# A change to a kernel

A Trainium2 kernel in raw Bass. Each change is traced through the code before it is run; then its result is given, and at the end why.

## The inputs

From the reference program:

~~~python
D_MODEL = 1024
BATCH = 1
SEQ = 512
DEPTH = 1
D_MIX = D_MODEL
D_HGRN = D_MIX // 2
HGRN_HEAD_DIM = 128
HGRN_HEADS = D_HGRN // HGRN_HEAD_DIM
HGRN_CHUNK = 64
D_ATTN = D_MIX - D_HGRN
ATTN_HEAD_DIM = 64
ATTN_HEADS = D_ATTN // ATTN_HEAD_DIM
DILATED_PATTERNS = ((128, 1), (512, 4), (2048, 16))
D_IN_PROJ = 4 * D_HGRN + 3 * D_ATTN
N_EXPERTS = 32
TOP_K = 4
D_EXPERT = D_MODEL
SWIGLU_ALPHA = 1.702
SWIGLU_LIMIT = 7.0
MOE_BLOCK = 128
NORM_EPS = 1e-6
kernel_name = 'hymba_hgrn2_dilated_moe_block'
_drawn_inputs = setup_inputs
def setup_inputs(seed: int = 0) -> dict:
    key = jax.random.key(seed)
    ks = jax.random.split(key, 16)
    f32 = jnp.float32
    nrm = lambda k, shape, scale: jax.random.normal(k, shape, f32) * scale
    return {
        'x': jax.random.normal(ks[0], (BATCH, SEQ, D_MODEL), f32),
        'norm1_g': 1.0 + nrm(ks[1], (DEPTH, D_MODEL), 0.02),
        'w_in': nrm(ks[2], (DEPTH, D_MODEL, D_IN_PROJ), D_MODEL ** -0.5),
        'hgrn_lb_logits': nrm(ks[3], (DEPTH + 1, D_HGRN), 0.5),
        'hgrn_norm_g': 1.0 + nrm(ks[4], (DEPTH, D_HGRN), 0.02),
        'attn_norm_g': 1.0 + nrm(ks[5], (DEPTH, D_ATTN), 0.02),
        'w_out': nrm(ks[6], (DEPTH, D_MIX, D_MODEL), D_MIX ** -0.5),
        'norm2_g': 1.0 + nrm(ks[7], (DEPTH, D_MODEL), 0.02),
        'router_w': nrm(ks[8], (DEPTH, D_MODEL, N_EXPERTS), D_MODEL ** -0.5),
        'router_b': nrm(ks[9], (DEPTH, N_EXPERTS), 0.01),
        'w_up': nrm(ks[10], (DEPTH, N_EXPERTS, D_MODEL, 2 * D_EXPERT), D_MODEL ** -0.5),
        'b_up': nrm(ks[11], (DEPTH, N_EXPERTS, 2 * D_EXPERT), 0.01),
        'w_down': nrm(ks[12], (DEPTH, N_EXPERTS, D_EXPERT, D_MODEL), D_EXPERT ** -0.5),
        'b_down': nrm(ks[13], (DEPTH, N_EXPERTS, D_MODEL), 0.01),
        'final_norm_g': 1.0 + nrm(ks[14], (D_MODEL,), 0.02),
    }
def setup_inputs(seed=0):
    import zlib
    import numpy as np
    out = dict(_drawn_inputs(seed))
    spreads = {}
    factors = {'hgrn_norm_g': 3.163, 'b_up': 8.0, 'b_down': 8.0, 'final_norm_g': 2.872}
    for name, (base, spread) in spreads.items():
        noise = np.random.default_rng([zlib.crc32(name.encode()), seed]).standard_normal(out[name].shape)
        drawn = base * np.exp(spread * noise) if base else spread * noise
        out[name] = __import__('jax').numpy.asarray(drawn.astype(out[name].dtype))
    for name, factor in factors.items():
        out[name] = (out[name] * factor).astype(out[name].dtype)
    return out
~~~

## The kernel

This version passes the check below. Parts that the changes do not touch are left out, as marked.

~~~python
import math
from contextlib import ExitStack
import numpy as np
import concourse.bass as bass
from concourse import mybir
F32 = mybir.dt.float32
F32R = mybir.dt.float32r
BF16 = mybir.dt.bfloat16
I32 = mybir.dt.int32
ALU = mybir.AluOpType
ACT = mybir.ActivationFunctionType
AX = mybir.AxisListType
P = 128
SEQ = 512
TT = SEQ // P
D = 1024
DK = D // P
# ... lines 18 to 23 left out
NE = 32
TOPK = 4
# ... lines 26 to 35 left out
UPC = DK
DNC = DK // 2
NC = UPC + DNC
LARGES = (NE - 4) // 2
STEP = P // 4
BIG, LESS = 3, 2
BLK = BIG * STEP
BIAS_ROWS = 3 * NE
QUARTER = D // 4
PEELED = 28
AFTER = PEELED
# ... lines 47 to 52 stand in the diff
    cols = {}
    cols["ident"] = (p == f) * 1.0
    cols["ones"] = np.ones((P, P))
    cols["before"] = (p < f) * 1.0
    cols["iota"] = np.broadcast_to(f, (P, P)) * 1.0
    blocks = []
    for delta in range(TT - 1, -1, -1):
        d = P * delta + p - f
        count = np.zeros((P, P))
        for window, dil in PATTERNS:
            count += (d >= 0) & (d % dil == 0) & (d // dil <= window // dil)
        blocks.append(np.where(count > 0, np.log(np.maximum(count, 1)) * DH ** 0.5, NEG))
    cols["pairs"] = np.concatenate(blocks, 1)
    cols["chunk_causal"] = ((p // CH == f // CH) & (p <= f)) * 1.0
    cols["chunk_go"] = np.broadcast_to((np.arange(SEQ) % CH != 0)[None, :], (P, SEQ)) * 1.0
# ... lines 68 to 79 stand in the diff
        at += a.shape[1]
    return np.concatenate(list(cols.values()), 1).astype(np.float32), where
def hybrid_moe_block(nc, x, norm1_g, w_in, lb_logits, hgrn_g, attn_g, w_out, norm2_g, router_w,
                     router_b, w_up, b_up, w_down, b_down, final_g, consts, out, where):
# ... lines 84 to 87 left out
    acc_dram = nc.dram_tensor("expert_rows", (SEQ + P, D), F32, kind="Internal").ap()
    normed_dram = nc.dram_tensor("normed_rows", (SEQ + P, D), F32, kind="Internal").ap()
    ctx = ExitStack()
    with ctx:
        sems = {}
        def S(name):
            if name not in sems:
                sems[name] = ctx.enter_context(nc.semaphore(name))
            return sems[name]
        top = [16512]
        def at(name, shape, dt=F32):
            size = int(np.prod(shape[1:])) * (2 if dt is BF16 else 4)
# ... lines 100 to 106 stand in the diff
            a, b = where[name]
            return C[:, a:b]
        ident, ones = cst("ident"), cst("ones")
        bias_up = at("bias_up_parts", [BIAS_ROWS, NF], BF16)
        bias_down = at("bias_down_parts", [BIAS_ROWS, D], BF16)
        pos_t = at("pos_t", [P, TT, NE + 2])
        vals_t = at("vals_t", [P, TT, NE + 2, 2])
        row_t = at("row_t", [P, NE + 2], I32)
        row_f = at("row_f", [P, NE + 2])
        row_s = at("row_twice", [P, NE + 2])
        gate_t = at("gate_t", [P, BIG, NE + 2])
        block_off = at("block_off", [P, MAXX])
        small = at("small", [P, 336])
        CNT = at("counts_i", [P, 2 * MAXX + 8], I32)
        rb_rows = at("rb_rows", [P, NE])
        shared = top[0]
        def over(name, shape, offset, dt=F32):
            return nc.alloc_sbuf_tensor_at(name, shape, dt, offset=offset)
        X = at("x_rows", [P, TT, D])
        ht0 = top[0]
        HT = at("h_T", [P, DK, SEQ])
# ... lines 128 to 173 left out
        H2 = over("h2_rows", [P, TT, D], v0 + 16384)
# ... lines 175 to 181 left out
        LG = over("router_work", [P, 8, TT * NE], oa0)
# ... lines 183 to 190 left out
        XQ = over("gathered_quarters", [P, BIG, QUARTER], xg0)
        xq = over("x_slots_turned", [P, BIG, DK, STEP], xg0 + 4096)
        xs = over("x_slots", [P, DK, BLK], xg0 + 4096)
        LN = over("lin", [P, BIG * 256], xg0 + 7168)
        GL = over("glu", [P, BIG, 256], xg0 + 7168)
        SG = over("sig", [P, BIG * 256], xg0 + 10240)
        As = over("a_slots", [P, BIG, 2 * DNC, STEP], xg0 + 13312)
        As_last = over("a_slots_last", [P, LESS, 2 * DNC, STEP], xg0 + 4096)
        SELT_last = over("token_sel_last", [P, SEQ], xg0, F32R)
        YP = over("y_parts", [P, 2, D], oa0, F32R)
        Y = over("y_rows", [P, D], oa0 + 4096)
        top[0] = hg0 + 49152
        sel0 = top[0]
        SEL = at("slot_sel", [P, TT, P])
        SEL1 = at("slot_sel_next", [P, TT, P])
        BSU = at("bias_sel_up", [BIAS_ROWS, STEP], BF16)
        BSD = at("bias_sel_down", [BIAS_ROWS, STEP], BF16)
        ID = at("expert_ids", [P, NE + 2], I32)
        ES = at("bias_row_at", [P, NE + 1])
# ... lines 210 to 216 stand in the diff
        order_work = over("order_work", [P, 8 * NE], oa0 + 4096)
        TW = over("turn_work", [P, TOPK, TT, NE], oa0 + 4096)
# ... lines 219 to 225 stand in the diff
        items = over("item_work", [P, MAXX, NE], sel0)
        itw = over("block_work", [P, 2 * TT, NE], oa0 + 8192)
        XF = over("expert_sums", [P, TT, D], pair_at[OVER_PAIR])
        GF = over("final_g_rows", [P, D], pair_at[OVER_PAIR + 2])
        YF = over("final_out", [P, TT, D], pair_at[OVER_PAIR + 1])
        PS = ctx.enter_context(nc.psum_tensor("psum", [P, 8, 512], F32))
# ... lines 232 to 248 left out
        key_col, rank, is_small, place = (small[0:NE, 112 + n:113 + n] for n in range(4))
# ... lines 250 to 308 left out
        U = PS[:, 0:BIG, :]
        Yp = PS[:, 4:6, :]
        T = PS[:, 6:8, :].rearrange("p b (k m) -> p (b k) m", m=P)
        Tflat = PS[:, 6:8, :].rearrange("p b f -> p (b f)")
# ... lines 313 to 318 stand in the diff
        t_full, t_free = S("t_full"), S("t_free")
        xs_ready = S("xs_ready")
        sel_ready, idxg_ready = S("sel_ready"), S("idxg_ready")
        slot_ready, turns_ready = S("slot_ready"), S("turns_ready")
        gathered, acc_added, idxs_ready, y_ready = S("gathered"), S("acc_added"), S("idxs_ready"), S("y_ready")
# ... lines 324 to 350 left out
            return Chunks(0, 0, UPC + NC * (p - 1))
        def over_chunks(j):
            return FurtherChunks(j, NC, NC * NE)
# ... lines 354 to 364 stand in the diff
        HALVES = BIGS = NE // 2
        MOVED = HALVES - 1
        X0, ROWS, X1 = range(3)
# ... lines 368 to 375 left out
        def rows_before(p):
            return 1 + sum(groups(q) for q in range(2, p + 1))
        def d_of_chunk(row, k):
            return row[:, k:k + (P - 1) * DK + 1:DK]
        def quarter(j):
            return slice(j * STEP, (j + 1) * STEP)
        block = ctx.enter_context(nc.Block())
        @block.sync
        def _(sp):
# ... lines 385 to 387 left out
            sp.dma_start(C[:, 0:2 * P], consts[:, 0:2 * P]).then_inc(S("c_in"), 16)
            sp.dma_start(vec_rows[0:8, :], norm1_g.rearrange("o (k p) -> (o k) p", p=P)).then_inc(S("vec_in"), 16)
            sp.dma_start(vec_rows[8:16, :], lb_logits.rearrange("r (k p) -> (r k) p", p=P)).then_inc(S("vec_in"), 16)
            sp.dma_start(vec_rows[16:20, :], hgrn_g.rearrange("o (k p) -> (o k) p", p=P)).then_inc(S("vec_in"), 16)
            sp.dma_start(vec_rows[20:24, :], attn_g.rearrange("o (k p) -> (o k) p", p=P)).then_inc(S("vec_in"), 16)
# ... lines 393 to 399 stand in the diff
                if 3 <= c < 3 + TT + 1:
                    sp.dma_start(acc_dram[(c - 3) * P:(c - 2) * P, :], ZR[:, :]).then_inc(S("zeros_out"), 16)
# ... lines 402 to 419 left out
            def load_pair(q, n, m, e):
# ... lines 421 to 423 left out
                if kind == "up":
                    src = w_up[bass.ds(e, 1), c * P:(c + 2) * P, :].rearrange("e (p t) n -> p (e t n)", t=2)
                else:
                    src = w_down[bass.ds(e, 1), 2 * c * P:2 * (c + 2) * P, :].rearrange("e (p t) n -> p (e t n)", t=4)
                sp.dma_start(pair_raw[q.slot(m) // 2][:, :], src).then_inc(raw_landed[q.slot(m) // 2], 16)
            def step(q, e_up, e_down):
                for n in range(0, NC, 2):
# ... lines 431 to 436 stand in the diff
            full(sp, "oT", 3)
            sp.dma_start(G2[:, :], norm2_g.to_broadcast([P, D])).then_inc(S("g2_in"), 16)
            load_pair(SECOND, 0, 0, 1)
            norv = normed_dram[0:SEQ, :].rearrange("(t p) d -> p t d", p=P)
            for i in range(TT):
# ... lines 442 to 446 left out
                sp.dma_start(norv[:, i, :], H2[:, i, :]).then_inc(S(f"normed_out{i}"), 16)
# ... lines 448 to 451 left out
            def expert_at(n):
                return sp.value_load(ID[0:1, bass.ds(n, 1)], min_val=0, max_val=NE - 1)
            sp.wait_ge(ids_ready, 1)
            for p in range(2, PEELED):
                step(step_chunks(p), expert_at(p), expert_at(p - 1))
            for p in range(AFTER, NE):
                step(step_chunks(p), expert_at(p), expert_at(p - 1))
# ... lines 459 to 465 stand in the diff
                sp.dma_start(XF[:, i, :], accv[:, i, :]).then_inc(S(f"xf_in{i}"), 16)
            sp.wait_ge(S("blocks_known"), 1)
            nx = sp.value_load(CNT[0:1, 0:1], min_val=0, max_val=len(TURNS))
            sp.wait_ge(S("xf_added"), TT)
            for turn, (first, end) in enumerate(TURNS):
                with sp.If(nx > turn):
                    sp.wait_ge(S("items_ready"), 1)
                    with sp.Fori(first, end) as j:
                        ex = sp.value_load(CNT[0:1, bass.ds(j + MAXX, 1)], min_val=0, max_val=NE - 1)
# ... lines 475 to 484 left out
        def _(pool):
            pool.memset(warm[:, 0:1], 1.0).then_inc(S("warm"), 1)
            pool.memset(ZR[:, :], 0.0).then_inc(S("zero_rows"), 1)
            for m in range(4):
                n, k = m // 2, m % 2 * 2
                pool.wait_ge(S("w_out_high"), m + 1)
                pool.tensor_tensor(WOL[:, 1, n, k:k + 2, :], Wb[:, 1, n, k:k + 2, :], WOH[:, n, k:k + 2, :].bitcast(F32),
                                   ALU.subtract).then_inc(S("w_out_low"), 1)
            def gather(g, col):
                pool.sem_inc(S("rows_wanted"), 1)
                pool.tensor_copy(IDXG[0:BLK, 0:1], row_t[0:BLK, bass.ds(col, 1)]).then_inc(idxg_ready, 1)
                pool.wait_ge(idxg_ready, g + 1)
                pool.sem_inc(S("gathers_begun"), 1)
                pool.indirect_dma_start(XG[:, :], None, normed_dram, bass.IndirectOffsetOnAxis(IDXG[:, 0:1], 0),
                                        bounds_check=None, oob_is_err=False).then_inc(gathered, 16)
            def gather_quarters(p):
                pool.wait_ge(gathered, rows_before(p - 1) * 16)
                if p == 2:
                    pool.wait_ge(t_full, X1 + 1)
# ... lines 504 to 506 left out
                pool.tensor_copy(IDXQ[:, 0:groups(p)], row_q[:, 0:groups(p), bass.ds(expert_at(p), 1)].rearrange("p g o -> p (g o)")
                                 ).then_inc(S("idxq_ready"), 1)
                pool.wait_ge(S("idxq_ready"), p - 1)
                pool.sem_inc(S("gathers_begun"), 1)
                for g in range(groups(p)):
                    pool.indirect_dma_start(XQ[:, g, :], None, normed_dram.rearrange("r (j f) -> (r j) f", j=4),
# ... lines 513 to 525 stand in the diff
            for i in range(TT):
                pool.wait_ge(S(f"normed_out{i}"), 16)
            pool.wait_ge(t_free, ROWS + 1)
            pool.sem_inc(idxg_ready, 2)
            pool.indirect_dma_start(XG[:, :], None, normed_dram, bass.IndirectOffsetOnAxis(IDXG[:, 0:1], 0),
                                    bounds_check=None, oob_is_err=False).then_inc(gathered, 16)
# ... lines 532 to 535 left out
            gather_quarters(3)
            def moe_step(moved, ahead):
                if moved.n == BIG:
# ... lines 539 to 545 stand in the diff
                pool.wait_ge(S(f"xf_in{i}"), 16)
                pool.tensor_tensor(X[:, i, :], X[:, i, :], XF[:, i, :], ALU.add).then_inc(S("xf_added"), 1)
            pool.wait_ge(S("blocks_known"), 1)
# ... lines 549 to 570 left out
        def _(act):
# ... lines 572 to 582 left out
            act.activation(XN[:, 2, :], X[:, 2, :], ACT.Copy, scale=r1[:, 2:3]).then_inc(S("xn_third"), 1)
            def w_high(c):
# ... lines 585 to 591 left out
                act.activation(dst, WPR[:, c % 2, :, :], ACT.Copy).then_inc(S("w_in_high"), 1)
# ... lines 593 to 595 left out
            for k in range(DK):
                full(act, "hT", k)
                act.activation(HX[:, k, :], bank("hT", k), ACT.Copy, scale=g1c[:, k:k + 1]).then_inc(S("h_high"), 1)
# ... lines 599 to 606 left out
            for h in range(HH):
                w_high(8 + h)
                full(act, "q", h)
                act.activation(Q[:, h, :], bank("q", h), ACT.Copy).then_inc(free_sem("q", h), 1)
# ... lines 611 to 618 left out
            for j in range(4):
                full(act, "v", j)
                act.activation(V[:, j, :], bank("v", j), ACT.Copy).then_inc(free_sem("v", j), 1)
            def projected(h, j):
# ... lines 623 to 626 left out
                else:
                    buf = {"aq": AQ, "ak": AK, "av": AV}[g]
                    act.activation(buf[:, j, :], bank(g, j), ACT.Copy).then_inc(free_sem(g, j), 1)
# ... lines 630 to 647 left out
            for h in range(AH):
# ... lines 649 to 662 left out
                if h in W_OUT_AFTER:
# ... lines 664 to 671 left out
                    act.activation(WOH[:, n, k:k + 2, :], Wb[:, 1, n, k:k + 2, :], ACT.Copy).then_inc(S("w_out_high"), 1)
# ... lines 673 to 677 left out
            for j in range(4):
                full(act, "oT", j)
                act.activation(OTH[:, j, :], bank("oT", j), ACT.Copy, scale=agc[:, j:j + 1]).then_inc(S("attn_high"), 1)
            def silu(q, n, up_chunks_end):
# ... lines 682 to 684 left out
                lin, sig = (b[:, 0:n * 256].rearrange("p (m t f) -> p m t f", t=4, f=STEP) for b in (LN, SG))
                act.activation(lin, Uflat[:, 0:2 * n, :, :, 1], ACT.Copy, bias=1.0 / ALPHA, scale=1.0 / ALPHA).then_inc(lin_ready, 1)
                act.activation(sig, Uflat[:, 0:2 * n, :, :, 0], ACT.Silu, scale=ALPHA).then_inc(u_free, 1)
            def expert_at(n):
                return act.value_load(ID[0:1, bass.ds(n, 1)], min_val=0, max_val=NE - 1)
            def y_highs(n, column, banks, part):
                for j in range(4):
                    for g in range(n):
                        ins = act.activation(YP[quarter(g), part, j * 256:(j + 1) * 256], banks[quarter(j), g, :], ACT.Copy,
                                             scale=gate_t[quarter(j), g, bass.ds(column, 1)])
                    ins.then_inc(y_high, 1)
# ... lines 696 to 702 stand in the diff
                        ins = act.activation(Y[quarter(g), j * 256:(j + 1) * 256], Yp2[r, g, :], ACT.Copy,
                                             scale=gate_t[r, g, bass.ds(column, 1)])
                ins.then_inc(y_ready, 1)
            def outputs(q, down_chunks_end):
                if q.n == BIG:
                    y_rows(q.nth, expert_at(q.expert), down_chunks_end)
                else:
                    act.wait_ge(chunk_used, down_chunks_end)
                    if not isinstance(q.nth, int) or q.nth:
                        act.wait_ge(added, q.nth * MOVES)
                    y_highs(LESS, expert_at(q.expert), Yp2, 0)
            def bias_row(buf, row, done):
                act.activation(buf[:, :], ones[0:BIAS_ROWS, 0:STEP], ACT.Copy, scale=row).then_inc(done, 1)
            def of_expert(e):
                return cst("expert_row")[0:BIAS_ROWS, bass.ds(e, 1)]
            def of_place(n):
                return ES[0:BIAS_ROWS, bass.ds(n, 1)]
# ... lines 720 to 725 left out
            def router_half(i, n):
# ... lines 727 to 729 left out
                act.activation(H2T[:, i % 2, 4 * n:4 * n + 4, :], bank("h2T", i, n).rearrange("p (k m) -> p k m", m=P),
                               ACT.Copy).then_inc(free_sem("h2T", i, n), 1)
            full(act, "xa", 2 * TT - 1)
            act.wait_ge(S("c_rest"), 16)
            bias_row(BSU, of_expert(0), bsu_ready)
            for i in range(TT):
                for n in range(2):
                    freed(act, "x2", i, n)
                    c = slice(n * 512, (n + 1) * 512)
                    act.activation(H2[:, i, c], X[:, i, c], ACT.Square, accum_out=ss2[:, i, n:n + 1]).then_inc(S("ss2"), 1)
                    if i and n == 0:
                        router_half(i - 1, 1)
                act.wait_ge(S("mean_eps"), 5 + i)
                root(act, r2[:, i:i + 1], mean2[:, i:i + 1])
            router_half(TT - 1, 1)
# ... lines 745 to 754 stand in the diff
            silu(0, groups(0), FIRST.count(UPC))
            act.wait_ge(ids_ready, 1)
            moe_step(1, SECOND, None, groups(1))
            act.wait_ge(S("turn_gates"), 1)
            for p in range(2, PEELED):
                moe_step(p, step_chunks(p), Place(p - 2), groups(p))
            for p in range(AFTER, NE):
                moe_step(p, step_chunks(p), Place(p - 2), groups(p))
            act.wait_ge(chunk_used, END.count(1 - DNC))
# ... lines 764 to 770 stand in the diff
            nx = act.value_load(CNT[0:1, 0:1], min_val=0, max_val=len(TURNS))
            more = act.value_load(CNT[0:1, 1:2], min_val=0, max_val=MAXX)
            for turn, (first, end) in enumerate(TURNS):
                with act.If(nx > turn):
                    with act.Fori(first, end) as j:
                        act.wait_ge(S("items_ready"), 1)
                        ex = act.value_load(CNT[0:1, bass.ds(j + MAXX, 1)], min_val=0, max_val=NE - 1)
                        bias_row(BSU, of_expert(ex), bsu_ready)
                        bias_row(BSD, of_expert(ex), bsd_ready)
                        silu(j + NE, BIG, over_chunks(j).count(UPC))
                        act.wait_ge(chunk_used, over_chunks(j).count(NC))
                        act.wait_ge(added, (j + MOVED) * MOVES)
                        y_highs(BIG, 0, Yp2, 0)
# ... lines 784 to 791 left out
        def _(dve):
            link_count = [0]
            def link(ins):
                link_count[0] += 1
                ins.then_inc(S("dve_link"), 1)
                dve.wait_ge(S("dve_link"), link_count[0])
# ... lines 798 to 839 left out
            for k in range(DK):
                dve.wait_ge(S("h_high"), k + 1)
                dve.scalar_tensor_tensor(HL[:, k, :], bank("hT", k), g1c[:, k:k + 1], HX[:, k, :].bitcast(F32),
                                         ALU.mult, ALU.subtract).then_inc(free_sem("hT", k), 1)
# ... lines 844 to 847 left out
            dve.tensor_tensor(lbe[:, 4:8], lbc[:, 4:8], lbm, ALU.subtract).then_inc(S("lb_shifted"), 1)
# ... lines 849 to 890 left out
            def decays(h):
# ... lines 892 to 895 left out
                link(dve.tensor_tensor_scan(B[:, :], cst("chunk_go"), F[:, h, :], 0.0, ALU.mult, ALU.add))
# ... lines 897 to 899 left out
                dve.tensor_tensor(chunked(DE[:, :]), end, bc, ALU.subtract).then_inc(S("decays"), 1)
                dve.tensor_tensor(chunked(DD[:, :]), bc, mid, ALU.subtract).then_inc(S("decays"), 1)
# ... lines 902 to 910 left out
            dve.wait_ge(S("c_rest"), 16)
# ... lines 912 to 1024 left out
            for j in range(4):
                dve.wait_ge(S("attn_high"), j + 1)
                dve.scalar_tensor_tensor(OTL[:, j, :], bank("oT", j), agc[:, j:j + 1], OTH[:, j, :].bitcast(F32),
                                         ALU.mult, ALU.subtract).then_inc(free_sem("oT", j), 1)
# ... lines 1029 to 1049 left out
            def choose(t):
# ... lines 1051 to 1062 left out
                dve.scalar_tensor_tensor(LG[:, 2, tile], logit, fourth, LG[:, 4, tile], ALU.is_gt, ALU.add).then_inc(S("selected"), 1)
# ... lines 1064 to 1079 left out
                    normed(i)
            choose(TT - 1)
            normed(TT - 1)
# ... lines 1083 to 1090 stand in the diff
            link(dve.tensor_copy(counts, bank("pos")[:, TT * NE:TT * NE + NE]))
            def slot_values():
                link(dve.tensor_scalar(pos_t[:, :, 0:NE], lgv(5), -1.0, None, ALU.add))
                link(dve.tensor_tensor(vals_t[:, :, 0:NE, 0:1].rearrange("p t e o -> p t (e o)"), spread(cst("tok"), NE), pos_t[:, :, 0:NE], ALU.subtract))
            def gates():
                dve.wait_ge(S("lg_exp"), 1)
                link(dve.tensor_tensor(LG[:, 1, :], LG[:, 1, :], LG[:, 2, :], ALU.mult))
# ... lines 1098 to 1100 left out
            def order_experts():
                link(dve.scalar_tensor_tensor(key_row, counts, float(NE), cst("iota")[:, 0:NE], ALU.mult, ALU.subtract))
                link(dve.tensor_copy(twice[0:NE, :].rearrange("p (a e) -> p a e", a=4), ident[0:NE, 0:NE].unsqueeze(1).broadcast_to([NE, 4, NE])))
                link(dve.tensor_tensor(diag[0:NE, :], key_row[0:NE, :], ident[0:NE, 0:NE], ALU.mult))
                link(dve.tensor_reduce(key_col, diag[0:NE, :], AX.X, ALU.add))
# ... lines 1106 to 1113 stand in the diff
                link(dve.tensor_scalar(perm[0:NE, :], cst("iota")[0:NE, 0:NE + 1], place, None, ALU.is_equal))
                dve.tensor_scalar(diag[0:NE, :], ident[0:NE, 0:NE], is_small, None, ALU.mult).then_inc(order_ready, 1)
            def ordered():
# ... lines 1117 to 1120 left out
                dve.tensor_scalar(ID[:, 0:NE], Yflat[:, 0:NE], float(SEQ), None, ALU.add).then_inc(ids_ready, 1)
            last = small[:, 128:160]
            def further_blocks():
                ext, cnt = small[:, 96:128], small[:, 160:192]
                link(dve.scalar_tensor_tensor(cnt, cut_row[:, :], float(STEP), counts, ALU.mult, ALU.add))
                link(dve.tensor_scalar(ext, cnt, float(BLK), None, ALU.is_gt))
                for k in range(2, FURTHER + 1):
                    link(dve.scalar_tensor_tensor(ext, cnt, float(k * BLK), ext, ALU.is_gt, ALU.add))
                link(dve.tensor_tensor_scan(last, ones[:, 0:NE], ext, 0.0, ALU.mult, ALU.add))
                turns = ext[:, 0:len(TURNS)]
                link(dve.tensor_scalar(turns, cst("turn_from"), last[:, NE - 1:NE], None, ALU.is_lt))
                link(dve.tensor_reduce(cnt[:, 0:1], turns, AX.X, ALU.add))
                link(dve.tensor_tensor(turns, turns, cst("turn_size"), ALU.mult))
# ... lines 1134 to 1152 left out
            def block_values():
# ... lines 1154 to 1160 left out
                link(dve.tensor_tensor(vals_t[:, :, 0:NE, 0:1].rearrange("p t e o -> p t (e o)"), spread(cst("tok"), NE), place_of, ALU.subtract))
                dve.tensor_copy(CNT[:, MAXX:2 * MAXX], itf[:, :]).then_inc(S("items_ready"), 1)
            def make_sel(col, offset=None):
                for i in range(TT):
                    p_col = pos_t[:, i, bass.ds(col, 1)]
                    if offset is None:
                        ins = dve.tensor_scalar(SEL[:, i, :], cst("iota"), p_col, None, ALU.is_equal)
                    else:
                        ins = dve.tensor_scalar(SEL[:, i, :], cst("iota"), p_col, offset, ALU.subtract, ALU.is_equal)
                    ins.then_inc(sel_ready, 1)
            def gate_rows(src, cols):
                for g in range(BIG):
                    for j in range(4):
                        ins = dve.tensor_copy(gate_t[j * STEP:(j + 1) * STEP, g, cols], src[g * STEP:(g + 1) * STEP, :])
                return ins
            def slot_rows(use, col):
                dve.wait_ge(t_full, use + 1)
                dump = cst("dump_row")[:, 0:1]
                dve.tensor_tensor(row_f[:, bass.ds(col, 1)], Tflat[:, 0:1], dump, ALU.add)
                dve.tensor_tensor(row_t[:, bass.ds(col, 1)], Tflat[:, 0:1], dump, ALU.add).then_inc(slot_ready, 1)
# ... lines 1181 to 1187 stand in the diff
                link(dve.tensor_tensor_scan(LG[:, 4, :], cst("tile_go"), sel, 0.0, ALU.mult, ALU.add))
                link(dve.tensor_tensor(LG[:, 4, :], LG[:, 4, :], sel, ALU.mult))
                grid = TW.rearrange("p k t e -> p k (t e)")
                turn = cst("iota")[:, 1:1 + TOPK].unsqueeze(2).broadcast_to([P, TOPK, TT * NE])
                link(dve.tensor_tensor(grid, LG[:, 4, :].unsqueeze(1).broadcast_to([P, TOPK, TT * NE]), turn, ALU.is_equal))
                for n in range(2):
                    for k in range(TOPK):
                        dve.tensor_tensor(TB[:, k, :, :, n:n + 1].rearrange("p t e o -> p t (e o)"), TW[:, k, :, :],
                                          vals_t[:, :, 0:NE, n:n + 1].rearrange("p t e o -> p t (e o)"), ALU.mult)
                dve.tensor_tensor(TP.rearrange("p k t e -> p k (t e)"), grid, pos.unsqueeze(1).broadcast_to([P, TOPK, TT * NE]), ALU.mult
                                  ).then_inc(S("turn_values"), 1)
# ... lines 1199 to 1210 stand in the diff
                for g in range(LESS):
                    for half in range(2):
                        dve.tensor_scalar(row_s[quarter(2 * half + g), 0:NE], rows[quarter(g), 0:NE, 0], dump[quarter(g), :], None, ALU.add)
                for g in range(BIG):
                    for j in range(4):
                        ins = dve.tensor_scalar(row_q[quarter(j), g, :], rows[quarter(g), 0:NE, 0], 4.0,
                                                cst("dump_quarter")[quarter(g), j:j + 1], ALU.mult, ALU.add)
                ins.then_inc(S("quarter_rows"), 1)
                gate_rows(rows[:, 0:NE, 1], slice(0, NE)).then_inc(S("turn_gates"), 1)
                for t in range(TT):
                    ins = dve.tensor_scalar(tokens[:, t * P:(t + 1) * P], cst("iota"), float(t * P), None, ALU.add)
                link(ins)
            def x_rows(use, n):
                dve.wait_ge(t_full, use + 1)
                dve.tensor_copy(xs[:, :, 0:n * STEP], T[:, :, 0:n * STEP]).then_inc(t_free, 1)
            def x_turned(p, up_chunks_end):
                dve.wait_ge(gathered, rows_before(p) * 16)
                dve.wait_ge(chunk_used, up_chunks_end)
                n = groups(p)
# ... lines 1230 to 1244 left out
            def y_lows(q, n, column, banks, part):
                for j in range(4):
                    dve.wait_ge(y_high, q * 4 + (j + 1))
                    c = slice(j * 256, (j + 1) * 256)
                    for g in range(n):
                        low = YP[quarter(g), 1, c] if n == BIG else YP[quarter(LESS + g), part, c]
                        ins = dve.scalar_tensor_tensor(low, banks[quarter(j), g, :], gate_t[quarter(g), g, bass.ds(column, 1)],
                                                       YP[quarter(g), part, c].bitcast(F32), ALU.mult, ALU.subtract)
                    if j % 2:
                        ins.then_inc(y_low, 1)
            def token_sels(n, column, sel):
                rows, row = (slice(0, BLK), row_f) if n == BIG else (slice(0, P), row_s)
                dve.tensor_scalar(sel[rows, :], tokens[rows, :], row[rows, bass.ds(column, 1)], None, ALU.is_equal).then_inc(token_sel, 1)
# ... lines 1258 to 1264 left out
                    add_part(by_tile(m), banks[m % len(banks)]).then_inc(added, 1)
            def expert_at(n):
                return dve.value_load(ID[0:1, bass.ds(n, 1)], min_val=0, max_val=NE - 1)
# ... lines 1268 to 1274 stand in the diff
                        ins = dve.tensor_scalar(Y[quarter(g), j * 256:(j + 1) * 256], Yp2[r, g, :],
                                                gate_t[r, g, bass.ds(column, 1)], None, ALU.mult)
                ins.then_inc(y_ready, 1)
            def outputs(q, down_chunks_end, banks):
                if q.n == BIG:
                    y_rows(q.nth, expert_at(q.expert), down_chunks_end)
                else:
                    y_lows(q.nth, LESS, expert_at(q.expert), Yp2, 0)
                    add_moved(q.nth, banks)
            def moe_step(p, q, moved, before, n, n_next, also=()):
                if moved is not None:
                    outputs(moved, q.count(0), MOVE_BANKS)
                if before.n == LESS:
                    token_sels(LESS, expert_at(before.expert), SELT)
# ... lines 1289 to 1295 left out
                    blocks()
                dve.wait_ge(chunk_used, q.count(NC))
                a_rows(p, n, As)
# ... lines 1299 to 1309 stand in the diff
            turn_values()
            turn_sels()
            dve.wait_ge(chunk_used, FIRST.count(UPC))
            x_rows(X1, groups(1))
            turn_rows()
            swiglu(0, groups(0))
            a_rows(0, groups(0), As)
            moe_step(1, SECOND, None, Place(0), groups(1), groups(2))
            blocks_in = {2: (further_blocks, block_starts), 3: (block_offsets, block_values)}
            for p in range(2, PEELED):
                moe_step(p, step_chunks(p), Place(p - 2), Place(p - 1), groups(p), groups(p + 1), blocks_in.get(p, ()))
            for p in range(AFTER, NE):
                moe_step(p, step_chunks(p), Place(p - 2), Place(p - 1), groups(p), groups(p + 1) if p < NE - 1 else None)
# ... lines 1323 to 1325 left out
            last_column = expert_at(NE - 1)
            y_lows(HALVES - 2, LESS, expert_at(NE - 2), Yp2, 0)
            token_sels(LESS, last_column, SELT_last)
            y_lows(HALVES - 1, LESS, last_column, Yp_last, 1)
# ... lines 1330 to 1364 left out
        def _(pe):
# ... lines 1366 to 1393 left out
            def project(g, j):
                c = 4 * GORDER.index(g) + j
                rows = g in ("v", "av")
                pe.wait_ge(S("w_in_low"), c - j + 4 if rows else c + 1)
# ... lines 1398 to 1445 left out
            def hgrn_outputs(h):
# ... lines 1447 to 1450 left out
                for i in range(TT):
                    pe.matmul(o[:, i, :], A[:, b, i, :], V[:, i, h * P:(h + 1) * P], start=(i == 0), stop=False,
                              skip_group_check=True)
                for c in range(1, NCH):
                    r = slice(c % 4 * CH, (c % 4 + 1) * CH)
                    ins = pe.matmul(o[r, c // 4, :], QB[:, b, c * CH:(c + 1) * CH], ST[:, c, :], start=False, stop=(c == NCH - 1),
                                    skip_group_check=True)
# ... lines 1458 to 1577 left out
            def select(n, use, col):
                pe.wait_ge(sel_ready, n * TT + TT)
                pe.wait_ge(t_free, use)
# ... lines 1581 to 1583 left out
                ins.then_inc(t_full, 1)
            def next_rows():
                pe.wait_ge(sel_ready, 2 * TT)
                pe.wait_ge(t_free, ROWS)
                for i in range(TT):
                    ins = pe.matmul(Tflat[:, 0:2], SEL1[:, i, :], vals_t[:, i, 1:3, 0], start=(i == 0), stop=(i == TT - 1))
                ins.then_inc(t_full, 1)
# ... lines 1591 to 1603 left out
            def x_transposed(g, use, n):
                pe.wait_ge(gathered, g * 16)
                pe.wait_ge(t_free, use)
                pe.sem_inc(S("row_turns"), 1)
                rows = n * STEP
                for k in range(DK):
                    ins = pe.transpose(T[:, k, 0:rows], d_of_chunk(XG[0:rows, :], k), ident[0:rows, 0:rows])
                ins.then_inc(t_full, 1)
# ... lines 1612 to 1622 left out
            def up_chunk(q, c, n, turned=False):
                if c % 2 == 0:
                    pe.wait_ge(raw_landed[q.slot(c) // 2], q.landed(c))
                w = raw[q.slot(c)]
                for g in range(n):
                    slots = xq[:, g, c, :] if turned else xs[:, c, quarter(g)]
                    for j in range(4):
                        ins = pe.matmul(U[quarter(j), g, :], slots, up_columns(w, j), start=False, stop=(c == UPC - 1))
                ins.then_inc(chunk_used, 1)
            def down_bias(p, n, y_free, banks=Yp2):
# ... lines 1633 to 1636 left out
                for g in range(n):
                    for j in range(4):
                        pe.matmul(banks[quarter(j), g, :], BSD[:, :], bias_down[:, j * 256:(j + 1) * 256], start=(g % 2 == 0), stop=False,
                                  skip_group_check=True)
# ... lines 1641 to 1669 left out
            def moe_step(p, q, moved, n_before, n, n_next):
                up_bias(p, n)
                if p == 1:
                    pe.wait_ge(t_free, X1 + 1)
                else:
                    pe.wait_ge(xs_ready, p - 1)
                for c in range(UPC):
                    up_chunk(q, c, n, p > 1)
                    if moved is not None and moved.n == LESS and 3 <= c < 7:
                        move(moved.nth, moved.nth, LESS, 2 * c - 6, MOVE_BANKS)
                        move(moved.nth, moved.nth, LESS, 2 * c - 5, MOVE_BANKS)
# ... lines 1681 to 1684 left out
                elif moved.n == LESS:
                    y_free = added, moved.nth * MOVES + MOVES
                else:
                    y_free = y_ready, moved.nth * 2 + 2
                down_bias(p - 1, n_before, y_free)
                for c in range(DNC):
                    down_chunk(q, UPC + c, c, n_before)
# ... lines 1692 to 1708 stand in the diff
                    x_transposed(1, X1, groups(1))
            turns()
            moe_step(1, SECOND, None, groups(0), groups(1), groups(2))
            for p in range(2, PEELED):
                moe_step(p, step_chunks(p), Place(p - 2), groups(p - 1), groups(p), groups(p + 1))
            for p in range(AFTER, NE):
                moe_step(p, step_chunks(p), Place(p - 2), groups(p - 1), groups(p), groups(p + 1) if p < NE - 1 else None)
            down_bias(NE - 1, LESS, (t_free, OVER), Yp_last)
            for c in range(DNC):
                if c == 2:
                    pe.wait_ge(u_free, NE)
                    pe.wait_ge(token_sel, HALVES - 1)
                    pe.wait_ge(y_low, 2 * HALVES - 2)
# ... lines 1722 to 1724 left out
                down_chunk(END, c, c, LESS, As_last, Yp_last)
            pe.wait_ge(token_sel, HALVES)
            for m in range(MOVES):
                if m % TT == 0:
                    pe.wait_ge(y_low, 2 * HALVES - 1 + m // TT)
# ... lines 1730 to 1734 left out
            for turn, (first, end) in enumerate(TURNS):
                with pe.If(nx > turn):
                    with pe.Fori(first, end) as j:
# ... lines 1738 to 1745 left out
                        pe.wait_ge(t_free, j * 2 + (OVER + 2))
# ... lines 1747 to 1754 left out
def kernel(**inputs):
# ... lines 1756 to 1760 left out
    consts, where = shape_constants()
# ... lines 1762 to 1768 left out
~~~

## The check

Each version is built for the chip and then run in the instruction-level simulator with its race detector on. The run must end, and the outputs must be finite and agree with the reference within bounds. A version can fail by a data race, a semaphore race, a deadlock, NaN or inf, wrong values, a read of memory that it has not written, or a refusal by the build. The simulator fills memory that was never written with NaN and refuses most reads of bytes that still belong to an earlier tile.

## Change 1, to the kernel above

~~~diff
--- before.py
+++ after.py
@@ -47,6 +47,10 @@
 OVER_PAIR = 3
 MOVES = 2 * TT
 FURTHER = -(-(SEQ + STEP) // BLK) - 1
+def rank_of_slot():
+    s = np.arange(STEP)
+    inner = s // 4 + 8 * np.array([0, 2, 1, 3])[s % 4]
+    return np.concatenate([inner + g * STEP for g in range(BIG)] + [np.arange(BLK, P)])
 def shape_constants():
     p = np.arange(P)[:, None]
     f = np.arange(P)[None, :]
@@ -68,12 +72,13 @@
     cols["tile_go"] = np.broadcast_to((np.arange(TT * NE) % NE != 0)[None, :], (P, TT * NE)) * 1.0
     cols["free"] = np.concatenate([p >= 2, np.where(p < 2, p, 0)], 1) * 1.0
     cols["tok"] = P * np.arange(TT)[None, :] + p - SEQ
-    cols["dump_row"] = np.concatenate([SEQ + p, 0 * p], 1)
-    cols["dump_quarter"] = TOPK * (SEQ + p) + np.arange(4)[None, :]
+    cols["dump_row"] = np.concatenate([SEQ + p, SEQ + rank_of_slot()[:, None]], 1)
+    cols["dump_quarter"] = 4 * (SEQ + rank_of_slot()[:, None]) + np.arange(4)[None, :]
     cols["expert_row"] = (p % NE == np.arange(NE + 2)[None, :]) * 1.0
     cols["item"] = np.broadcast_to(np.arange(MAXX)[None, :], (P, MAXX)) * 1.0
     cols["turn_from"] = np.broadcast_to(np.array([a for a, _ in TURNS])[None, :], (P, len(TURNS))) * 1.0
     cols["turn_size"] = np.broadcast_to(np.array([b - a for a, b in TURNS])[None, :], (P, len(TURNS))) * 1.0
+    cols["slot_rank"] = np.broadcast_to(rank_of_slot()[None, :], (P, P)) * 1.0
     at, where = 0, {}
     for name, a in cols.items():
         where[name] = (at, at + a.shape[1])
@@ -100,7 +105,7 @@
             t = nc.alloc_sbuf_tensor_at(name, shape, dt, offset=top[0])
             top[0] += -(-size // 32) * 32
             return t
-        CW = max(b for _, b in where.values())
+        CW = where["slot_rank"][0]
         c0 = top[0]
         C = at("shape_consts", [P, CW])
         def cst(name):
@@ -210,7 +215,8 @@
         cut_row = at("cut_row", [P, NE])
         itf2 = at("item_small", [P, MAXX])
         IDXG = at("gather_rows", [P, 1], I32)
-        IDXS = at("scatter_rows", [P, 1], I32)
+        IDXT = at("scatter_quarter_rows", [P, BIG], I32)
+        IDXS = at("scatter_rows", [P, BIG], I32)
         row_q = at("row_quarters", [P, BIG, NE], I32)
         IDXQ = at("gather_quarters", [P, BIG], I32)
         assert top[0] <= nc.sbuf_usable_end, (top[0], nc.sbuf_usable_end)
@@ -219,7 +225,8 @@
         TP = over("turn_pos_work", [P, TOPK, TT, NE], oa0 + 6144)
         TA = over("turn_sel", [P, TOPK, TT, BLK], oa0)
         spent = c0 + 4 * where["pairs"][0]
-        assert where["chunk_go"][1] - where["pairs"][0] >= 1024
+        assert where["chunk_go"][1] - where["pairs"][0] >= 1024 + P
+        slot_rank = over("slot_ranks", [P, P], spent + 4096)
         TB = over("turn_vals", [P, TOPK, TT, NE, 2], spent)
         tokens = over("token_numbers", [P, SEQ], spent)
         SELT = over("token_sel", [P, SEQ], spent + 2048, F32R)
@@ -313,6 +320,7 @@
         Uflat = PS[:, 0:BIG, :].rearrange("p b (m f t two) -> p (b m) t f two", m=2, t=4, two=2)
         Yflat = PS[:, 4:6, :].rearrange("p b f -> p (b f)")
         Yp2 = Yflat.rearrange("p (g f) -> p g f", f=256)
+        Xp = Tflat.rearrange("p (g f) -> p g f", f=QUARTER)
         Yp_last = Tflat.rearrange("p (g f) -> p g f", f=256)
         raw_landed = [S(f"raw_landed{s}") for s in range(RAW // 2)]
         chunk_used = S("chunk_used")
@@ -354,11 +362,11 @@
         FIRST, SECOND, END = Chunks(0, 0, 0), step_chunks(1), step_chunks(NE)
         assert OVER_PAIR * 2 >= NC * NE % RAW
         def groups(p):
-            return BIG if p < 3 or (p % 2 == 0 and p < NE - 2) else LESS
+            return BIG if p < 2 or (p % 2 == 1 and p < NE - 1) else LESS
         def nth(p):
             if groups(p) == BIG:
-                return p if p < 2 else p // 2 + 1
-            return p - (NE - HALVES) if p >= NE - 2 else (p - 3) // 2
+                return p if p < 2 else (p + 1) // 2
+            return p - (NE - HALVES) if p >= NE - 2 else (p - 2) // 2
         class Place:
             def __init__(self, p):
                 self.n, self.nth, self.expert = groups(p), nth(p), p
@@ -393,7 +401,7 @@
             sp.dma_start(vec_rows[24:32, :], norm2_g.rearrange("o (k p) -> (o k) p", p=P)).then_inc(S("vec_in"), 16)
             for c in range(4 * len(GORDER)):
                 if c == 2:
-                    sp.dma_start(C[:, 2 * P:], consts[:, 2 * P:]).then_inc(S("c_rest"), 16)
+                    sp.dma_start(C[:, 2 * P:], consts[:, 2 * P:CW]).then_inc(S("c_rest"), 16)
                     sp.dma_start(rb_rows[:, :], router_b.to_broadcast([P, NE])).then_inc(S("rb_in"), 16)
                     sp.wait_ge(S("zero_rows"), 1)
                     sp.dma_start(normed_dram[SEQ:SEQ + P, :], ZR[:, :]).then_inc(S("zeros_out"), 16)
@@ -431,6 +439,7 @@
                     load_pair(q, n, n, e_up if n < UPC else e_down)
             load_pair(FIRST, 6, 6, 0)
             freed(sp, "gT", HH - 1)
+            sp.dma_start(slot_rank[:, :], consts[:, CW:CW + P]).then_inc(S("slot_rank_in"), 16)
             for n in range(0, 6, 2):
                 load_pair(FIRST, n, n, 0)
             sp.wait_ge(S("attn_read"), AH)
@@ -459,7 +468,7 @@
             e31 = expert_at(NE - 1)
             for n in range(UPC, NC, 2):
                 load_pair(END, n, n - UPC, e31)
-            sp.wait_ge(acc_added, BIGS * 16)
+            sp.wait_ge(acc_added, BIGS * BIG * 16)
             sp.wait_ge(chunk_used, step_chunks(NE - 1).count(0))
             accv = acc_dram[0:SEQ, :].rearrange("(t p) d -> p t d", p=P)
             for i in range(TT):
@@ -513,13 +522,17 @@
                                             bass.IndirectOffsetOnAxis(IDXQ[:, g:g + 1], 0),
                                             bounds_check=4 * SEQ - 1, oob_is_err=False).then_inc(gathered, 16)
             def scatter(q):
-                pool.tensor_copy(IDXS[0:BLK, 0:1], row_t[0:BLK, bass.ds(expert_at(q.expert), 1)]).then_inc(idxs_ready, 1)
+                rows = row_q[0:STEP, :, bass.ds(expert_at(q.expert), 1)].rearrange("p g o -> p (g o)")
+                pool.tensor_copy(IDXT[0:STEP, :], rows).then_inc(S("scatter_quarters"), 1)
+                pool.wait_ge(S("scatter_quarters"), q.nth + 1)
+                pool.tensor_scalar(IDXS[0:STEP, :], IDXT[0:STEP, :], 0.25, None, ALU.mult).then_inc(idxs_ready, 1)
                 pool.wait_ge(y_ready, q.nth * 2 + 2)
                 pool.wait_ge(idxs_ready, q.nth + 1)
                 pool.sem_inc(S("scatters_begun"), 1)
-                pool.indirect_dma_start(acc_dram, bass.IndirectOffsetOnAxis(IDXS[0:BLK, 0:1], 0), Y[0:BLK, :], None,
-                                        compute_op=ALU.add, bounds_check=SEQ - 1, oob_is_err=False).then_inc(acc_added, 16)
-                pool.wait_ge(acc_added, q.nth * 16 + 16)
+                for g in range(BIG):
+                    pool.indirect_dma_start(acc_dram, bass.IndirectOffsetOnAxis(IDXS[0:STEP, g:g + 1], 0), Y[quarter(g), :], None,
+                                            compute_op=ALU.add, bounds_check=SEQ - 1, oob_is_err=False).then_inc(acc_added, 16)
+                pool.wait_ge(acc_added, (q.nth + 1) * BIG * 16)
             def expert_at(n):
                 return pool.value_load(ID[0:1, bass.ds(n, 1)], min_val=0, max_val=NE - 1)
             pool.wait_ge(S("zeros_out"), 16 * (TT + 2))
@@ -539,7 +552,7 @@
                     scatter(moved)
                 if ahead is not None:
                     gather_quarters(ahead.expert)
-            for p in range(2, NE - 1):
+            for p in range(2, NE):
                 moe_step(Place(p - 2), Place(p + 2) if p + 2 < NE else None)
             pool.wait_ge(added, (MOVED - 1) * MOVES)
             for i in range(TT):
@@ -696,7 +709,7 @@
             def y_rows(nth, column, down_chunks_end):
                 act.wait_ge(chunk_used, down_chunks_end)
                 if not isinstance(nth, int) or nth:
-                    act.wait_ge(acc_added, nth * 16)
+                    act.wait_ge(acc_added, nth * BIG * 16)
                 for g in range(BIG):
                     for j in range(2):
                         r = quarter(j)
@@ -745,10 +758,6 @@
             act.activation(warm[:, 3:4], warm[:, 0:1], ACT.Exp).then_inc(S("tables"), 1)
             act.wait_ge(S("lg_shifted"), 1)
             act.activation(LG[:, 1, :], LG[:, 1, :], ACT.Exp).then_inc(S("lg_exp"), 1)
-            for t in range(TT):
-                act.wait_ge(S(f"normed_out{t}"), 16)
-            act.wait_ge(t_full, X0 + 1)
-            act.activation(xs[:, 0:4, :], T[:, 0:4, 0:BLK], ACT.Copy).then_inc(S("x0_upper"), 1)
             act.activation(warm[:, 2:3], warm[:, 0:1], ACT.Silu).then_inc(S("tables"), 1)
             act.wait_ge(chunk_used, 1)
             bias_row(BSU, of_expert(1), bsu_ready)
@@ -764,7 +773,7 @@
             bias_row(BSD, of_place(NE - 1), bsd_ready)
             outputs(Place(NE - 2), END.count(0))
             last_column = expert_at(NE - 1)
-            act.wait_ge(acc_added, BIGS * 16)
+            act.wait_ge(acc_added, BIGS * BIG * 16)
             act.wait_ge(chunk_used, END.count(DNC))
             y_highs(LESS, last_column, Yp_last, 1)
             act.wait_ge(S("blocks_known"), 1)
@@ -1083,8 +1092,9 @@
             full(dve, "pos")
             dve.wait_ge(S("selected"), TT)
             link(dve.scalar_tensor_tensor(LG[:, 5, :], bank("pos")[:, 0:TT * NE], 1.0, LG[:, 2, :], ALU.add, ALU.mult))
+            dve.wait_ge(S("slot_rank_in"), 16)
             for i in range(TT):
-                dve.tensor_scalar(SEL[:, i, :], cst("iota"), LG[:, 5, i * NE:i * NE + 1], -1.0, ALU.subtract, ALU.is_equal
+                dve.tensor_scalar(SEL[:, i, :], slot_rank[:, :], LG[:, 5, i * NE:i * NE + 1], -1.0, ALU.subtract, ALU.is_equal
                                   ).then_inc(sel_ready, 1)
             largest = top8[:, :, 0:1].broadcast_to([P, TT, NE])
             dve.tensor_tensor(lgv(1), lgv(0), largest, ALU.subtract).then_inc(S("lg_shifted"), 1)
@@ -1106,8 +1116,8 @@
                 link(dve.tensor_scalar(diag[0:NE, 2:NE], key_row[0:NE, 2:NE], key_col, None, ALU.is_gt))
                 link(dve.tensor_reduce(rank, diag[0:NE, 2:NE], AX.X, ALU.add))
                 link(dve.tensor_scalar(is_small, rank, float(LARGES), cst("free")[0:NE, 0:1], ALU.is_ge, ALU.mult))
-                link(dve.tensor_scalar(place, rank, 2.0, 2.0, ALU.mult, ALU.add))
-                link(dve.scalar_tensor_tensor(place, is_small, -float(2 * LARGES - 1), place, ALU.mult, ALU.add))
+                link(dve.tensor_scalar(place, rank, 2.0, 3.0, ALU.mult, ALU.add))
+                link(dve.scalar_tensor_tensor(place, is_small, -float(2 * LARGES + 1), place, ALU.mult, ALU.add))
                 link(dve.scalar_tensor_tensor(rank, is_small, -float(2 * NE), rank, ALU.mult, ALU.add))
                 link(dve.scalar_tensor_tensor(place, rank, float(2 * NE + 2), place, ALU.add, ALU.min))
                 link(dve.tensor_scalar(place, place, cst("free")[0:NE, 0:1], cst("free")[0:NE, 1:2], ALU.mult, ALU.add))
@@ -1181,7 +1191,7 @@
                 gate_rows(Tflat[:, 1:2], slice(0, 1)).then_inc(t_free, 1)
             def next_rows():
                 dve.wait_ge(t_full, ROWS + 1)
-                dve.tensor_tensor(IDXG[:, 0:1], Tflat[:, 0:1], cst("dump_row")[:, 0:1], ALU.add).then_inc(t_free, 1)
+                dve.tensor_tensor(IDXG[:, 0:1], Tflat[:, 0:1], cst("dump_row")[:, 1:2], ALU.add).then_inc(t_free, 1)
             def turn_values():
                 sel, pos = LG[:, 2, :], LG[:, 7, :]
                 link(dve.tensor_scalar(pos, LG[:, 5, :], -1.0, None, ALU.add))
@@ -1199,12 +1209,12 @@
                 dve.wait_ge(S("turn_values"), 1)
                 link(dve.tensor_reduce(turn_pos, TP.rearrange("p k t e -> p (k t) e"), AX.X, ALU.add))
             def turn_sels():
-                dve.tensor_tensor(TA.rearrange("p k t m -> p (k t) m"), cst("iota")[:, 0:BLK].unsqueeze(1).broadcast_to([P, TOPK * TT, BLK]),
+                dve.tensor_tensor(TA.rearrange("p k t m -> p (k t) m"), slot_rank[:, 0:BLK].unsqueeze(1).broadcast_to([P, TOPK * TT, BLK]),
                                   spread(turn_pos, BLK), ALU.is_equal).then_inc(S("turn_sels"), 1)
             def turn_rows():
                 dve.wait_ge(S("turn_rows"), 1)
                 rows = Yflat[0:BLK, 512:512 + 2 * NE].rearrange("p (e two) -> p e two", two=2)
-                dump = cst("dump_row")[:, 0:1]
+                dump = cst("dump_row")[:, 1:2]
                 dve.tensor_copy(row_t[:, NE:NE + 2], dump.broadcast_to([P, 2]))
                 dve.tensor_scalar(row_t[0:BLK, 0:NE], rows[:, 0:NE, 0], dump[0:BLK, :], None, ALU.add).then_inc(turns_ready, 1)
                 dve.tensor_scalar(row_f[0:BLK, 0:NE], rows[:, 0:NE, 0], dump[0:BLK, :], None, ALU.add)
@@ -1268,7 +1278,7 @@
             def y_rows(nth, column, down_chunks_end):
                 dve.wait_ge(chunk_used, down_chunks_end)
                 if not isinstance(nth, int) or nth:
-                    dve.wait_ge(acc_added, nth * 16)
+                    dve.wait_ge(acc_added, nth * BIG * 16)
                 for g in range(BIG):
                     for j in range(2, 4):
                         r = quarter(j)
@@ -1299,11 +1309,13 @@
             order_experts()
             slot_values()
             for i in range(TT):
-                dve.tensor_scalar(SEL1[:, i, :], cst("iota"), pos_t[:, i, 1:2], None, ALU.is_equal).then_inc(sel_ready, 1)
+                dve.tensor_scalar(SEL1[:, i, :], slot_rank[:, :], pos_t[:, i, 1:2], None, ALU.is_equal).then_inc(sel_ready, 1)
             for i in range(TT):
                 dve.wait_ge(S(f"normed_out{i}"), 16)
             dve.wait_ge(t_full, X0 + 1)
-            dve.tensor_copy(xs[:, 4:DK, :], T[:, 4:DK, 0:BLK]).then_inc(t_free, 1)
+            for g in range(BIG):
+                ins = dve.transpose(xq[:, g, :, :], Xp[:, g, :].rearrange("p (i k) -> p k i", k=DK))
+            ins.then_inc(t_free, 1)
             ordered()
             next_rows()
             gates()
@@ -1692,17 +1704,16 @@
             for i in range(TT):
                 pe.wait_ge(sel_ready, i + 1)
                 pe.wait_ge(S("h2_rows"), i + 1)
-                for k in range(DK):
-                    ins = pe.matmul(T[:, k, 0:BLK], d_of_chunk(H2[:, i, :], k), SEL[:, i, 0:BLK], start=(i == 0 and k % 4 == 0),
-                                    stop=(i == TT - 1), skip_group_check=True)
+                for g in range(BIG):
+                    for j in range(4):
+                        ins = pe.matmul(Xp[quarter(j), g, :], SEL[:, i, quarter(g)], H2[:, i, j * QUARTER:(j + 1) * QUARTER],
+                                        start=(i == 0 and g % 2 == 0), stop=(i == TT - 1), skip_group_check=True)
             ins.then_inc(t_full, 1)
             order()
             up_bias(0, groups(0))
-            pe.wait_ge(S("x0_upper"), 1)
+            pe.wait_ge(t_free, X0 + 1)
             for c in range(UPC):
-                if c == 4:
-                    pe.wait_ge(t_free, X0 + 1)
-                up_chunk(FIRST, c, groups(0))
+                up_chunk(FIRST, c, groups(0), True)
                 if c == 0:
                     next_rows()
                 if c == 5:
~~~

### Trace

1. Hunks, in order.
   - `rank_of_slot()` is new. `dump_row` column 1 and `dump_quarter` use it, and a last constant `slot_rank` is added; `CW` stops before it.
   - `IDXT` is added and `IDXS` becomes [P,3].
   - `slot_rank` overlays `spent + 4096`; `Xp` views banks 6-7.
   - `groups`/`nth` swap parity; `place` constants follow.
   - SP loads `slot_rank` after `freed(sp, "gT", HH - 1)`.
   - Scatter becomes three 32-row DMAs, and the `acc_added` waits scale by BIG. Pool's loop runs to NE.
   - ACT's X0 copy and `x0_upper` go. DVE transposes X0 from PSUM into `xq`, and PE produces X0 through `Xp`.
   - `SEL`, `SEL1` and `TA` compare with `slot_rank`.

2. Is the permutation a bijection inside each group? For s=0,1,2,3 `inner` is 0,16,8,24; for s=4 it is 1; for s=31 it is 7+24=31. Ranks 0..31 occur once, then 32..63, 64..95, and 96..127 unchanged. A LESS block keeps slots 0..63, which are ranks 0..63.
   A filled slot gives `tok - pos` = token-512-rank, and dump column 1 adds 512+rank, so the token returns. An empty slot gives 512+rank. `slot_rows` still uses column 0 (512+p) with `make_sel` on `iota`, so further blocks stay consistent. Any unprinted use of the old zero column is not visible.

3. Does `slot_rank` fit, and who writes it? From `pairs` to the end of `chunk_go` is 512+128+512=1152 columns, exactly 1024+128. TB ends at byte 4096; `slot_rank` takes 4096..4608, the last 128 columns of `chunk_go`. `consts[:, CW:CW + P]` is that constant because `CW` is now `where["slot_rank"][0]`, its first column. The DVE reads follow `dve.wait_ge(S("slot_rank_in"), 16)`; `SEL1` and `turn_sels` come later on DVE.
   Could the DMA overtake a `chunk_go` read? The printed reader is the linked scan in `decays(h)`. SP waits for `gT` of the last head. The producer lines of `gT` are left out; by name it is the last head's result, after its decays. Nothing printed contradicts that. SBUF otherwise grows by 32 bytes.

4. Schedule counts. BIG is 0,1,3,5..29, which is 16. LESS is 2,4..28,30,31, which is 16. `nth` for BIG: 3→2, 29→15. For LESS: 2→0, 28→13, 30→14, 31→15.
   `place`: large ranks 0..13 give 3..29 odd. A small rank gives 2r+3-29: 14→2, 27→28, 28→30, 29→32. The next two lines take the minimum with r+2, so 29→31 and the others stay. All thirty places are met.
   Gathers total 1+14*3+16*2=75, as before.

5. Last steps. Pool's `range(2, NE)` reaches p=31 with `Place(29)`, the last BIG block, so scatters number 16 and increments 16*48=768, which is `BIGS * BIG * 16`. At p=31 ACT and DVE wait 15*48=720, supplied by the scatter of expert place 27 at p=29. No cycle appears there.
   `token_sels` runs for before=2,4..28 and 30: 15 times, the `HALVES - 1` that PE waits for. `y_low` then reaches 30.
   `Y` shares bytes with `YP[:,1,:]`. Printed LESS work before the last uses part 0, and the last `y_highs(..., 1)` follows `acc_added` 768. The added count 14*8 that Pool wants is complete with place 28 at p=30.
   First trips: p=2 and p=3 move BIG 0 and 1, and p=4 moves LESS nth 0. `TA`, under `YP`, is read by PE's `turns()` before step 1, and ACT's `chunk_used` wait comes later.

6. Does X0 arrive in the right layout? PE writes `Xp[quarter(j), g, :]` from `SEL[:, i, quarter(g)]` and H2 columns j*256..: 32 partitions by 256 columns. g=0,1 lie in bank 6 and g=2 in bank 7. At i=0, `start` at g=0 and g=2 clears each quadrant of its bank once; g=1 finds clear bits and overwrites. The Trainium skill's PSUM page states this per bank and quadrant, so no partial sum is lost. All of `Xp[:, 0:3, :]` is written.
   DVE transposes 32x32 blocks: `xq[32j+i, g, k, m]` = slot m, position 256j+8i+k = 8p+k. That is `d_of_chunk`, the old layout, and `up_chunk(..., True)` reads `xq[:, g, c, :]`. Input and output are fp32, the output is in SBUF, and there is one PSUM input. The PSUM page lists VectorE's PSUM reads of any dtype as legal; the VectorE page's transpose table names SBUF as the target and does not forbid a PSUM source.

7. Removed ACT block. Its waits on `normed_out` guarded the H2 overlay. DVE keeps all four of them plus `t_full`. ACT's later `silu(0)` waits for `chunk_used`, which PE reaches only after `t_free >= X0 + 1`, hence after DVE's waits. `t_free` still gets one increment for X0, so ROWS and X1 keep their numbers.
   Can PE and DVE deadlock? PE issues `order()` and `up_bias` before waiting. DVE runs `order_experts`, which issues `order_ready`, then the transposes, and only then `ordered()`. `x_rows` rewrites `xs` over `xq` only after `FIRST.count(UPC)`. It closes.

8. Scatter indices. `row_q[0:32, g, e]` holds 4*row for slot 32g+s with j=0, since `dump_quarter` column 0 is 4*(512+rank). Times 0.25 is exact in fp32. `IDXT` is waited on by `scatter_quarters >= nth+1` before it is read; its rewrite follows the previous `idxs_ready` wait. `IDXS` is rewritten only after the previous `acc_added` total. The source is `Y[quarter(g)]`, the matching slots. The lines of Pool's section that would wait for `quarter_rows` are left out; `gather_quarters` already reads `row_q` before any scatter.

9. Do the three accumulating DMAs race? They are issued with no wait between them and add into `acc_dram`. The DMA page warns that an accumulate beside another access of the same bytes loses writes. One expert's filled slots name different tokens, and empty slots give rows of at least 512, dropped by `bounds_check=SEQ - 1`. So no two touch the same row, and the next scatter waits for all 48 increments. Only a detector that takes the whole `acc_dram` as each destination would object; the printed lines do not settle that. Waits on `acc_added` use full totals only, so partial counts from the three cannot satisfy one early.

10. Weighing. Counts, layout, places and ordering agree. The riskiest new access is the trio of unordered accumulating scatters, closed by distinct rows and `pool.wait_ge(acc_added, (q.nth + 1) * BIG * 16)`. Second is `slot_rank` over `chunk_go`, closed by `freed(sp, "gT", HH - 1)` as far as the print shows. The forecast is a pass, with a data race as the likeliest failure.

Verdict before the run: it passes the check (chance of passing: 75 in 100).

### Result

The version passed the check. It also gave the right result on a Trainium2 chip.

## Why change 1 passed

A near version failed with a data race:

~~~text
RaceCondition: Serialization hazard (Pool instruction with Q7 core 2 reading SBUF partitions 32-47 then Pool instruction with Q7 core 0 reading SBUF partitions 32-47): the earlier instruction completes at semaphore $133 >= 96 and engine Pool has only waited for $133 >= 48 when the current instruction issues; two Q7 cores both reading, or both writing, the same 16 SBUF partitions at the same time can corrupt data and hang the Pool engine (seen on trn2 hardware). Make the Pool engine wait for the earlier instruction's completion before it issues the current one.
Earlier instruction:
[cut]
~~~

From that version to this one:

~~~diff
--- before.py
+++ after.py
@@ -216,4 +216,5 @@
         itf2 = at("item_small", [P, MAXX])
         IDXG = at("gather_rows", [P, 1], I32)
+        IDXT = at("scatter_quarter_rows", [P, BIG], I32)
         IDXS = at("scatter_rows", [P, BIG], I32)
         row_q = at("row_quarters", [P, BIG, NE], I32)
@@ -522,8 +523,8 @@
                                             bounds_check=4 * SEQ - 1, oob_is_err=False).then_inc(gathered, 16)
             def scatter(q):
-                column = expert_at(q.expert)
-                for g in range(BIG):
-                    ins = pool.tensor_copy(IDXS[0:STEP, g:g + 1], row_t[quarter(g), bass.ds(column, 1)])
-                ins.then_inc(idxs_ready, 1)
+                rows = row_q[0:STEP, :, bass.ds(expert_at(q.expert), 1)].rearrange("p g o -> p (g o)")
+                pool.tensor_copy(IDXT[0:STEP, :], rows).then_inc(S("scatter_quarters"), 1)
+                pool.wait_ge(S("scatter_quarters"), q.nth + 1)
+                pool.tensor_scalar(IDXS[0:STEP, :], IDXT[0:STEP, :], 0.25, None, ALU.mult).then_inc(idxs_ready, 1)
                 pool.wait_ge(y_ready, q.nth * 2 + 2)
                 pool.wait_ge(idxs_ready, q.nth + 1)
~~~

The easiest place to break was how `scatter` fetches its row numbers on Pool while quarter gathers are still in flight. The message gives the rule: two Q7 cores may not both read the same 16 partitions unless Pool has waited for the earlier instruction. Cores count from the operand's start partition.

The near version copied `row_t[quarter(g), ...]`. For g=1 the operand starts at partition 32, so core 0 reads 32-47. The earlier instruction had core 2 there, which fits an operand starting at 0. It is likely a gather of `gather_quarters(3)`, which reads `IDXQ[:, g:g+1]`. The counts match `gathered`: 16 for the first gather and 2*16 for p=2 give 48, which `pool.wait_ge(gathered, rows_before(p - 1) * 16)` waits for at p=3. Three more gathers reach 96, and no printed Pool line waits for that before `scatter` of place 0.

The passing version reads `row_q[0:STEP, :, ...]`, where `turn_rows` has already put every group's rows on partitions 0-31. `IDXT` and `IDXS` also start at 0, so a core meets only its own 16 partitions. `0.25` turns quarter rows back into rows, with a wait between the two instructions. The kernel before the change was protected because its copy from `row_t[0:BLK, ...]` started at 0.

The trace in hindsight. The forecast was right. Step 8 came closest to deciding it: it read the `row_q[0:32, g, e]` source and its wait, but checked values and order, not which Q7 core reads which partitions against gathers in flight. The real risk was thus left unclosed. Step 3 leaned on the left-out producer of `gT`, and step 8 on left-out lines of Pool's section. Step 6 took a PSUM source for the DVE transpose from the absence of a ban; the pass settles that for the simulator, and the right result on the chip shows it works there. The checker raised no objection to step 9's three unordered scatters, nor to step 3's overlay.

To carry over. When a Pool instruction is changed to read a partition slice, count its Q7 cores from the slice's start and compare them with every Pool instruction, gathers included, not yet waited for. Data laid out so that the operand starts at the same partition avoids the clash without a further wait.
